# A change to a kernel

A Trainium2 kernel in Tile. Each change is traced through the code before it is run; then its result is given, and at the end why.

## The inputs

From the reference program:

~~~python
D_MODEL = 1024
BATCH = 1
SEQ = 512
DEPTH = 1
CONV_DIM = D_MODEL
CONV_KERNEL = 31
SSM_EXPAND = 2
SSM_DIM = SSM_EXPAND * D_MODEL
SSM_HEAD_DIM = 64
SSM_HEADS = SSM_DIM // SSM_HEAD_DIM
SSM_GROUPS = 4
SSM_STATE = 128
SSM_CONV = 4
SSM_CHUNK = 128
SSM_BC = 2 * SSM_GROUPS * SSM_STATE
FFN_DIM = 2816
FFN_CONV = 3
DN_ALPHA = (2 * DEPTH) ** 0.25
DN_BETA = (8 * DEPTH) ** -0.25
LN_EPS = 1e-5
RMS_EPS = 1e-5
IN_SIZES = (2 * CONV_DIM, SSM_DIM, SSM_DIM + SSM_BC, SSM_HEADS, D_MODEL, D_MODEL)
IN_DIM = sum(IN_SIZES)
DEPTH_2 = 2
N_META = 16
MIX_WIDTH = D_MODEL
ATTN_WIDTH = MIX_WIDTH // 2
CONV_WIDTH = MIX_WIDTH - ATTN_WIDTH
HEAD_DIM = 64
N_Q_HEADS = ATTN_WIDTH // HEAD_DIM
N_KV_HEADS = 2
GROUP = N_Q_HEADS // N_KV_HEADS
KV_WIDTH = N_KV_HEADS * HEAD_DIM
CONV_GROUPS = 8
CONV_K = 3
WINDOW = 128
BLOCK = 128
LEAD_PAD = BLOCK - N_META
ROPE_THETA = 500000.0
ROT_DIM = HEAD_DIM // 4
D_FF = 4 * D_MODEL
IN_WIDTH = ATTN_WIDTH + 2 * KV_WIDTH + 3 * CONV_WIDTH
def setup_inputs(seed=0):
    out = dict(first_inputs(seed))
    for name, value in second_inputs(seed + 1).items():
        if name != "x":
            out[name + "_2"] = value
    return out
def setup_inputs(seed=0):
    import zlib
    import numpy as np
    out = dict(_drawn_inputs(seed))
    spreads = {}
    factors = {'conv_dw_b': 4.177,
     'conv_ln_g': 3.74,
     'conv_ln_b': 7.72,
     'ssm_conv_b': 6.191,
     'ssm_d': 6.994,
     'ssm_norm_w': 3.715,
     'ffn_dw_b': 6.411,
     'sinks_2': 8.0}
    for name, (base, spread) in spreads.items():
        noise = np.random.default_rng([zlib.crc32(name.encode()), seed]).standard_normal(out[name].shape)
        drawn = base * np.exp(spread * noise) if base else spread * noise
        out[name] = __import__('jax').numpy.asarray(drawn.astype(out[name].dtype))
    for name, factor in factors.items():
        out[name] = (out[name] * factor).astype(out[name].dtype)
    return out
~~~

## The kernel

This version passes the check below. Parts that the changes do not touch are left out, as marked.

~~~python
from contextlib import ExitStack
import numpy as np
import concourse.bass as bass
import concourse.tile as tile
from concourse import mybir
from concourse._compat import with_exitstack
F32 = mybir.dt.float32
F32R = mybir.dt.float32r
BF16 = mybir.dt.bfloat16
I32 = mybir.dt.int32
AF = mybir.ActivationFunctionType
ALU = mybir.AluOpType
AX = mybir.AxisListType
PSUM = bass.MemoryType.PSUM
ALPHA = float(2.0 ** 0.25)
SHUF = list(range(8, 16)) + list(range(0, 8)) + list(range(16, 32))
VEC = [
    ("ln_in_g", 0, 8), ("ln_in_b", 0, 8), ("conv_dw_w", 0, 248), ("conv_dw_b", 0, 8),
    ("conv_ln_g", 0, 8), ("conv_ln_b", 0, 8), ("ssm_conv_w", 0, 96), ("ssm_conv_b", 0, 24),
    ("ssm_norm_w", 0, 16), ("ssm_d", 0, 16), ("ssm_dt_bias", 0, 1), ("ssm_a_log", 0, 1),
    ("ln1_g", 0, 8), ("ln1_b", 0, 8), ("ffn_dw_w", 0, 132), ("ffn_dw_b", 0, 44),
    ("ln2_g", 0, 8), ("ln2_b", 0, 8),
# ... lines 23 to 27 left out
VOFF = {}
NV = 0
# ... lines 30 to 32 left out
C_ID, C_ONE, C_MEAN, C_LAST = 0, 128, 256, 384
C_COS, C_SIN = 512, 512 + 528
NC32 = 512 + 2 * 528
B_ID, B_SSD, B_ATT, B_SEL = 0, 128, 640, 1152
# ... lines 37 to 39 left out
SEGX = [(16, 256, 128, 2), (272, 256, 128, 2)]
CH = 16
NBLK = 8 * 72 + 64 + 128 + 64 + 8 * 44 + 22 * 12 + 2 * (8 * 18 + 64 + 8 * 32 + 32 * 8 + 16 * 4)
NCHUNK = (NBLK + CH - 1) // CH
class Weights:
    def __init__(self, g, src, order):
        self.g, self.src, self.order = g, src, order
        self.raw, self.units, self.held = {}, {}, set()
        self.loaded = self.done = 0
    def hold(self, skip, n):
        u = (len(self.order) + 7) // 8 + skip
        assert u >= self.done, (u, self.done)
        self.held |= set(range(u, u + n))
    def _ahead(self, unit):
        g, nc = self.g, self.g.nc
        while self.loaded < min(NCHUNK, unit // 2 + 2):
            c = self.loaded
            r = g.wraw.tile([128, 2, 8, 128], F32, tag="raw", name="raw")
            nc.sync.dma_start(r, self.src[c].rearrange("p (u k m) -> p u k m", u=2, k=8))
            self.raw[c] = r
            self.loaded += 1
        while self.done < min(2 * NCHUNK, unit + AHEAD):
            u = self.done
            if u in self.held:
                hi, lo = (g.A("wheld").rearrange("p a b -> p (a b)")[:, 0:1024]
                          .rearrange("p (k m) -> p k m", k=8) for _ in range(2))
            else:
                hi = g.whi.tile([128, 8, 128], F32R, tag="whi", name="whi")
                lo = g.wlo.tile([128, 8, 128], F32R, tag="wlo", name="wlo")
            r = self.raw[u // 2][:, u % 2]
            g.act_copy(hi, r)
            g.tt(lo, r, hi.bitcast(F32), op=ALU.subtract)
            self.units[u] = (hi, lo)
            self.done += 1
    def take(self, desc):
        n = len(self.order)
        assert n < NBLK
        if n % 8 == 0:
            self._ahead(n // 8)
            self.units.pop(n // 8 - 1, None)
        self.order.append(desc)
        hi, lo = self.units[n // 8]
        return hi[:, n % 8], lo[:, n % 8]
class Gen:
    pass
@with_exitstack
def block_kernel(ctx, tc, xin, meta, wst, wdt, vec, c32, c16, out, order):
# ... lines 87 to 89 left out
    pool = lambda n, b, **k: ctx.enter_context(tc.tile_pool(name=n, bufs=b, **k))
    const = pool("const", 1)
    g.wraw, g.whi, g.wlo = pool("wraw", 2), pool("whi", NW), pool("wlo", NW)
    pa, pf, sm = pool("pa", NA), pool("pf", NF), pool("sm", 6)
    pp = pool("pp", 8, space=PSUM)
    ws = Weights(g, wst, order)
    ctx.enter_context(tc.manual_schedule())
    def A(name, dt=F32R):
        return pa.tile([128, 2, 528], dt, tag="A", name=name)
    def F(name, dt=F32):
        return pf.tile([128, 528], dt, tag="F", name=name)
    def PM(name="pm"):
        return pp.tile([128, 512], F32, tag="p", name=name)
    def PX(name="px"):
        return pp.tile([128, 512], F32, tag="p", name=name)
    def S(shape, name, dt=F32):
        return sm.tile(shape, dt, tag=name, name=name)
    clk = {"pe": 0.0, "dve": 0.0, "act": 0.0}
    free = lambda ap: int(np.prod(ap.shape[1:]))
    def tt(o, a, b, op):
        clk["dve"] += 0.07 + 1.04e-3 * free(o)
        return nc.vector.tensor_tensor(o, a, b, op=op)
    def stt(o, a, c, b, op0, op1):
        clk["dve"] += 0.07 + 1.04e-3 * free(o)
        return nc.vector.scalar_tensor_tensor(o, a, c, b, op0=op0, op1=op1)
    def ts(o, a, c, d, **k):
        clk["dve"] += 0.07 + 0.52e-3 * free(o)
        return nc.vector.tensor_scalar(o, a, c, d, **k)
    def act(o, a, f, **k):
        clk["act"] += 0.2 + 0.833e-3 * free(o)
        return nc.scalar.activation(o, a, f, **k)
    def acopy(o, a):
        clk["act"] += 0.2 + 0.833e-3 * free(o)
        return nc.scalar.copy(o, a)
    def mmul(o, a, b, start, stop):
        n = free(b)
        clk["pe"] += 0.85e-3 * max(n, 64) * 2 if b.dtype == F32 else (0.42e-3 * n if n >= 256 else 0.21)
        r = nc.tensor.matmul(o, a, b, start=start, stop=stop)
        if g.mark:
            MARKS.append((r.ins.name, g.mark))
            g.mark = None
        return r
    def transpose(o, a, i):
        clk["pe"] += 0.11
        return nc.tensor.transpose(o, a, i)
    g.tt, g.act_copy, g.A = tt, acopy, A
    g.mark = None
    def mark(x):
        g.mark = x
    tasks, fill = [], []
    clk["tick"] = 0.0
    def start(gen, rate=None):
        t = [gen, rate, 0.0, 0.0]
        tasks.append(t)
        return t
    def step(t):
        try:
            t[3] = clk["pe"] + (next(t[0]) or 0.0)
            return True
        except StopIteration:
            if t in tasks:
                tasks.remove(t)
            return False
    def finish(t):
        while step(t):
            pass
    def tick():
        dt = clk["pe"] - clk["tick"]
        if dt < 1.2:
            return
        clk["tick"] = clk["pe"]
        clk["dve"] = max(clk["dve"], clk["pe"] - 5.0)
        for t in list(tasks):
            if t[1] is None:
                n = 0
                while clk["dve"] < clk["pe"] + 0.5 and n < 3 and clk["pe"] >= t[3] and step(t):
                    n += 1
                continue
            t[2] = min(t[2] + t[1] * dt, 2.0)
            while t[2] >= 1.0 and clk["pe"] >= t[3]:
                t[2] -= 1.0
                if not step(t):
                    break
        while fill and clk["dve"] < clk["pe"] - 0.5:
            was = clk["dve"]
            if not step(fill[0]):
                fill.pop(0)
            elif clk["dve"] == was:
                break
    cc = const.tile([128, C_COS], F32, tag="cc", name="cc")
    cb16 = const.tile([128, NC16], BF16, tag="cb16", name="cb16")
    vv = const.tile([128, NV], F32, tag="vv", name="vv")
    xr = []
    for i in range(4):
        t = A(f"xr{i}", F32)
        nc.sync.dma_start(t.rearrange("p a b -> p (a b)")[:, 0:1024], xin[i * 128:(i + 1) * 128, :])
        xr.append(t.rearrange("p a b -> p (a b)")[:, 0:1024])
        if i == 0:
            nc.scalar.dma_start(cc, c32[:, 0:C_COS])
            nc.scalar.dma_start(vv, vec)
            nc.scalar.dma_start(cb16, c16)
    ident, ones, mean, last = (cc[:, o:o + 128] for o in (C_ID, C_ONE, C_MEAN, C_LAST))
    identb = cb16[:, B_ID:B_ID + 128]
    mask_ssd = cb16[:, B_SSD:B_SSD + 512]
    mask_att = cb16[:, B_ATT:B_ATT + 512].rearrange("p (r k) -> p r k", r=2)
    sel = cb16[:, B_SEL:B_SEL + 32]
    def V(name, i=0, l=0):
        o = VOFF[name, l] + i
        return vv[:, o:o + 1]
    for name, n in (("conv_dw_w", 248), ("conv_ln_g", 8), ("conv_ln_b", 8), ("ssm_conv_w", 96),
                    ("ssm_conv_b", 24), ("ffn_dw_w", 66), ("ffn_dw_b", 22)):
        o = VOFF[name, 0]
        ts(vv[:, o:o + n], vv[:, o:o + n], 0.5, None, op0=ALU.mult)
    H = V
    def rsqrt(v, p, n):
        y, t = S([128, 4], "rs_y"), S([128, 4], "rs_t")
        y, t = y[:p, :n], t[:p, :n]
        ts(t.bitcast(I32), v.bitcast(I32), 1, None, op0=ALU.logical_shift_right)
        ts(y.bitcast(I32), t.bitcast(I32), -1.0, 1597463007.0, op0=ALU.mult, op1=ALU.add)
        for _ in range(3):
            tt(t, y, y, op=ALU.mult)
            stt(t, t, -0.5, v, op0=ALU.mult, op1=ALU.mult)
            stt(y, t, 1.5, y, op0=ALU.add, op1=ALU.mult)
        return y
    def colsum(acc, tk, nt):
        ps = PX("pcs")
        for j in range(nt):
            mmul(ps[:tk, j:j + 1], acc[:, j * tk:(j + 1) * tk], ones[:, 0:1], start=True, stop=True)
        return ps[:tk, :nt]
    def meansq(acc, tk, nt, width, eps):
        ps = colsum(acc, tk, nt)
        v = S([128, 4], "msv")[:tk, :nt]
        ts(v, ps, 1.0 / width, eps, op0=ALU.mult, op1=ALU.add)
        return v
    def rstd_bcast(acc, tk, nt, width, eps, square=False):
        yield 1.2
        v = meansq(acc, tk, nt, width, eps)
# ... lines 227 to 238 left out
        return ps[:, 0:nt * tk]
    def split(dst, src, lo_src=None):
        acopy(dst[0], src)
        tt(dst[1], src, dst[0].bitcast(F32), op=ALU.subtract)
    def gemm(acts, name, segs, mt, kt0=0):
        pss = [PM() for _ in segs]
        n = len(acts)
        for k in range(n):
            hi, lo = ws.take((name, kt0 + k, mt))
            for p, (c0, cn) in zip(pss, segs):
                mmul(p[:, :cn], hi, acts[k][:, 0, c0:c0 + cn], start=(k == 0), stop=False)
                mmul(p[:, :cn], hi, acts[k][:, 1, c0:c0 + cn], start=False, stop=False)
            for p, (c0, cn) in zip(pss, segs):
                mmul(p[:, :cn], lo, acts[k][:, 0, c0:c0 + cn], start=False, stop=(k == n - 1))
            tick()
        return [p[:, :cn] for p, (c0, cn) in zip(pss, segs)]
    def gemm_ab(acts, name, ms, segs, evac, then=None, kt0=0, first=None, again=False, bank=False):
        n = len(acts)
        blk, pss = {}, {}
# ... lines 258 to 290 left out
        def __init__(self, cn):
            self.t, self.cn, self.n, self.prev = F("sum")[:, :cn], cn, 0, None
        def square(self, x):
            self.flush()
            if self.n == 0:
                act(self.t, x, AF.Square)
            else:
                self.prev = F("sq")[:, :self.cn]
                act(self.prev, x, AF.Square)
            self.n += 1
        def flush(self):
            if self.prev is not None:
                tt(self.t, self.t, self.prev, op=ALU.add)
                self.prev = None
            return self.t
    ALL = [(0, 512)]
    def layer_norm(tiles, seg, cb, acc=None):
        c0, cn, tk, nt = seg
        sl = slice(c0, c0 + cn)
        if acc is None:
            acc = F("lnacc")[:, :cn]
            tt(acc, tiles[0][:, sl], tiles[1][:, sl], op=ALU.add)
            for i in range(2, 8):
                tt(acc, acc, tiles[i][:, sl], op=ALU.add)
                yield
        yield 1.2
        mu = PX("pmu")[:, :cn]
        mmul(mu, mean, acc, start=True, stop=True)
        yield 0.6
        sq = Sum(cn)
        for i in range(8):
            x = tiles[i][:, sl]
            tt(x, x, mu, op=ALU.subtract)
            sq.square(x)
            yield
        sq.flush()
        r = yield from rstd_bcast(sq.t, tk, nt, 1024, 1e-5)
        for i in range(8):
            x = tiles[i][:, sl]
            tt(x, x, r, op=ALU.mult)
            cb(i)
            yield
    def run(gen):
        for _ in gen:
            pass
# ... lines 336 to 353 left out
    xts = []
    for f in range(9):
        if f < 8:
# ... lines 357 to 359 left out
            t = F("xt")[:, 0:512]
            act(t, ps, AF.Identity, scale=V("ln_in_g", f), bias=V("ln_in_b", f))
            xts.append(t)
        if f:
            h_ = hA[f - 1]
            nc.vector.tensor_copy(h_[:, 0, 0:512], xts[f - 1])
            tt(h_[:, 1, 0:512], xts[f - 1], h_[:, 0, 0:512].bitcast(F32), op=ALU.subtract)
    vts, cts = {}, {}
    def conv31():
        for i in range(8):
            while i not in vts:
                yield
            v = vts[i]
            if i % 2 == 0:
                ct = A(f"c{i}", F32)
            c = cts[i] = ct[:, i % 2, 0:512]
            act(c, v, AF.Identity, scale=H("conv_dw_w", i * 31 + 30), bias=V("conv_dw_b", i))
            for j in range(29, -1, -1):
                s = 30 - j
                stt(c[:, s:], v[:, :512 - s], H("conv_dw_w", i * 31 + j), c[:, s:],
                    op0=ALU.mult, op1=ALU.add)
                yield
            del vts[i]
    mark("glu")
    conv = [conv31(), 1.0, 0.0, 0.0]
    for i in range(8):
        pa_, = gemm(hA, "w_in", ALL, i)
        pg_, = gemm(hA, "w_in", ALL, 8 + i)
        if i % 2 == 0:
            v_t = A(f"v{i}", F32)
        v = v_t[:, i % 2, 0:512]
        act(v, pg_, AF.Tanh, scale=0.5)
        stt(v, v, 1.0, pa_, op0=ALU.add, op1=ALU.mult)
        vts[i] = v
        if i == 0:
            fill.append(conv)
    DT = {}
    def time_steps():
        raw = A("wdt", F32).rearrange("p a b -> p (a b)")[:, 0:1024]
        nc.scalar.dma_start(raw, wdt)
        wh, wl = (A(f"wdt{j}").rearrange("p a b -> p (a b)")[:, 0:1024] for j in range(2))
        split((wh, wl), raw)
        ps = PM("pdt")
        for k in range(8):
            sl = slice(k * 128, (k + 1) * 128)
            mmul(ps, wh[:, sl], hA[k][:, 0, 0:512], start=(k == 0), stop=False)
            mmul(ps, wh[:, sl], hA[k][:, 1, 0:512], start=False, stop=False)
            mmul(ps, wl[:, sl], hA[k][:, 0, 0:512], start=False, stop=(k == 7))
        yield
        x = F("dtx")[:, 0:512]
# ... lines 410 to 414 left out
        act(e, e, AF.Exp, scale=-1.0)
# ... lines 416 to 426 left out
        tt(u, u, s, op=ALU.mult)
        ts(x, x, 0.0, None, op0=ALU.max)
        stt(x, u, 2.0, x, op0=ALU.mult, op1=ALU.add)
        ah = S([128, 1], "ahead")
        act(ah, V("ssm_a_log"), AF.Exp)
        ts(s, x, ah, -1.0, op0=ALU.mult, op1=ALU.mult)
        nc.vector.memset(e, 0.0)
        for c in range(4):
            nc.vector.tensor_tensor_scan(u[:, c * 128:(c + 1) * 128], s[:, c * 128:(c + 1) * 128],
                                         e[:, c * 128:(c + 1) * 128], 0.0, op0=ALU.add, op1=ALU.add)
        yield
        ahl = F("ahl", BF16)[:, 0:512]
        nc.vector.memset(ahl[96:128], 0.0)
        for p in range(3):
            q = slice(32 * p, 32 * p + 32)
            if p:
                acopy(s[q], u[q])
            for j in range(p):
                acopy(ahl[q], s[q])
                tt(s[q], s[q], ahl[q], op=ALU.subtract)
            acopy(ahl[q], s[q] if p else u[q])
        acopy(x[32:64], u[32:64])
        yield
        tok = A("tok", F32).rearrange("p a b -> p (a b)")[:, 0:640].rearrange("p (i c h) -> p i c h", i=5, c=4)
        dtT, nacs, dtds, cd, tmp = (tok[:, i] for i in range(5))
        pt = PX("pdt2")
        for c in range(4):
            transpose(pt[:, c * 64:(c + 1) * 64], x[:64, c * 128:(c + 1) * 128], ident[:64, :64])
        pv = pt[:, 0:256].rearrange("p (c h) -> p c h", c=4)
        nc.vector.tensor_copy(dtT, pv[:, :, 0:32])
        ts(nacs, pv[:, :, 32:64], -1.0, None, op0=ALU.mult)
        pl = PX("plast")
        mmul(pl[:, 0:128], last, nacs.rearrange("p c h -> p (c h)"), start=True, stop=True)
        plv = pl[:, 0:128].rearrange("p (c h) -> p c h", c=4)
        act(cd, plv, AF.Exp, scale=-1.0)
        tt(tmp, nacs, plv, op=ALU.subtract)
        act(tmp, tmp, AF.Exp)
        tt(dtds, dtT, tmp, op=ALU.mult)
        DT["t"] = ahl, dtT, nacs, dtds, cd
    XG, YN = {}, {}
    def xbc_tile(m, dst):
        ps, = gemm(hA, "w_in", ALL, 32 + m)
        act(dst, ps, AF.Identity, scale=H("ssm_conv_w", m * 4 + 3), bias=H("ssm_conv_b", m))
        for j in (2, 1, 0):
            s = 3 - j
            stt(dst[:, s:], ps[:, :512 - s], H("ssm_conv_w", m * 4 + j), dst[:, s:],
                op0=ALU.mult, op1=ALU.add)
        th = F("th")[:, 0:512]
        act(th, dst, AF.Tanh)
        stt(dst, th, 1.0, dst, op0=ALU.add, op1=ALU.mult)
    def ssd_in(gr):
        bc = A(f"bc{gr}", F32)
        xbc_tile(16 + gr, bc[:, 0, 0:512])
        xbc_tile(20 + gr, bc[:, 1, 0:512])
        xs = [A(f"x{gr}_{j}", F32) for j in range(2)]
        for j in range(4):
            xbc_tile(4 * gr + j, xs[j // 2][:, j % 2, 0:512])
        XG[gr] = (bc, xs)
    def ssd_core(gr):
        ahl, dtT, nacs, dtds, cd = DT["t"]
# ... lines 487 to 492 left out
        cbs = F("cbs")[:, 0:512]
# ... lines 494 to 497 left out
        btok = F("btok")[:, 0:384]
        acopy(btok, pbt[:, 0:384])
        pend = []
        def flush():
            while pend:
                pend.pop(0)()
        for hf in range(2):
            X = xs_[hf]
# ... lines 506 to 535 left out
            for t in range(2):
# ... lines 537 to 549 left out
                for r in range(2):
# ... lines 551 to 559 left out
                    tt(dec, dec, cbs, op=ALU.mult)
                    def products(t=t, r=r, py=py, dec=dec, e=e, xt=xt, X=X, hf=hf):
                        hc = 64 * (2 * t + r)
                        for c in range(4):
                            sl = slice(c * 128, (c + 1) * 128)
                            mmul(py[64 * r:64 * r + 64, sl], xt[:, c, hc:hc + 64], dec[:, sl],
                                 start=True, stop=True)
                        if r:
                            x_ = X[:, t, 0:512]
                            stt(x_, x_, V("ssm_d", 4 * gr + 2 * hf + t), py, op0=ALU.mult, op1=ALU.add)
                            tt(x_[:, 128:512], x_[:, 128:512], e, op=ALU.add)
# ... lines 571 to 573 left out
    def ssd_gate(gr):
        _, xs_ = XG.pop(gr)
        acc = F("zacc")[:, 0:512]
        for j in range(4):
            ps, = gemm(hA, "w_in", ALL, 16 + 4 * gr + j)
            y = xs_[j // 2][:, j % 2, 0:512]
            th = F("zth")[:, 0:512]
            act(th, ps, AF.Tanh, scale=0.5)
            stt(th, th, 1.0, ps, op0=ALU.add, op1=ALU.mult)
            stt(y, th, 0.5, y, op0=ALU.mult, op1=ALU.mult)
            if j == 0:
                act(acc, y, AF.Square)
            else:
                sq = F("sq")[:, 0:512]
                act(sq, y, AF.Square)
                tt(acc, acc, sq, op=ALU.add)
        return start(ssd_norm(gr, acc, xs_), 0.8)
    def ssd_norm(gr, acc, xs_):
        r = yield from rstd_bcast(acc, 128, 4, 512, 1e-5)
        for j in range(4):
            y = xs_[j // 2][:, j % 2, 0:512]
            stt(y, y, V("ssm_norm_w", 4 * gr + j), r, op0=ALU.mult, op1=ALU.mult)
            yn = A(f"yn{gr}_{j}")
            split((yn[:, 0, 0:512], yn[:, 1, 0:512]), y)
            YN[4 * gr + j] = yn
            yield
    CN = {}
    def conv_norm():
        def cb(i):
            x = cts[i]
            w = F("cw")[:, 0:512]
            act(w, x, AF.Identity, scale=H("conv_ln_g", i), bias=H("conv_ln_b", i))
            act(x, x, AF.Tanh, scale=H("conv_ln_g", i), bias=H("conv_ln_b", i))
            stt(x, x, 1.0, w, op0=ALU.add, op1=ALU.mult)
            CN[i] = A(f"cn{i}")
            split((CN[i][:, 0, 0:512], CN[i][:, 1, 0:512]), x)
            del cts[i]
        yield from layer_norm([cts[i] for i in range(8)], (0, 512, 128, 4), cb)
    gate = {}
    def gate_tile(which, m):
        pg, = gemm(hA, "w_in", ALL, 56 + 8 * which + m)
        if which == 1:
            t = F("gb")[:, 0:512]
        else:
            if m % 2 == 0:
                gate["t"] = A(f"ga{m}", F32)
            t = gate["t"][:, m % 2, 0:512]
        act(t, pg, AF.Tanh, scale=0.5)
        gate[which, m] = t
    part = {}
    def ssm_out(half, m):
        ps, = gemm([YN[8 * half + k] for k in range(8)], "w_ssm_out", ALL, m, kt0=8 * half)
        if half == 0:
            if m % 2 == 0:
                part["t"] = A(f"part{m}", F32)
            part[m] = part["t"][:, m % 2, 0:512]
            acopy(part[m], ps)
        else:
            t = gate.pop((1, m))
            tt(part[m], part[m], ps, op=ALU.add)
            stt(part[m], t, 1.0, part[m], op0=ALU.add, op1=ALU.mult)
    mix = []
    def conv_out(m):
        ps, = gemm([CN[k] for k in range(8)], "w_conv_out", ALL, m)
        t = gate.pop((0, m))
        stt(t, t, 1.0, ps, op0=ALU.add, op1=ALU.mult)
        tt(t, t, part[m], op=ALU.add)
        x = A(f"mix{m}")
        act(x[:, 0, 0:512], t, AF.Copy, scale=0.5)
        stt(x[:, 1, 0:512], t, 0.5, x[:, 0, 0:512].bitcast(F32), op0=ALU.mult, op1=ALU.subtract)
        mix.append(x)
    mark("C0")
    t = start(time_steps(), 0.5)
    step(t)
    ssd_in(0)
    finish(t)
    t = start(ssd_core(0), 0.45)
    mark("C1")
    ssd_in(1)
    finish(t)
    mark("z0")
    ssd_gate(0)
    t = start(ssd_core(1), 0.45)
    mark("C2")
    ssd_in(2)
    finish(t)
# ... lines 660 to 670 left out
    ssd_gate(2)
    mark("C3")
    ssd_in(3)
    t = start(ssd_core(3), 0.45)
    mark("ga")
    for m in range(2, 8):
        gate_tile(0, m)
    finish(t)
    mark("z3")
    n = ssd_gate(3)
    mark("gb01")
    finish(conv)
    gate_tile(1, 0)
    gate_tile(1, 1)
    finish(n)
    t = start(conv_norm(), 0.4)
    mark("ssm1")
    for m in range(8):
        if m < 6:
            gate_tile(1, m + 2)
        ssm_out(1, m)
    finish(t)
    mark("conv_out")
    ws.hold(8, 6)
    for m in range(8):
        conv_out(m)
    RS = {}
# ... lines 698 to 702 left out
        c0, cn = SEG512[si][:2]
# ... lines 704 to 713 left out
    def x_seg(si):
        c0, cn, tk, nt = SEG512[si]
        return 16 + c0, cn, tk, nt
    def ln1(si):
        c0, cn, _, _ = SEG512[si]
        def cb(i):
            x = RS[i][:, 16 + c0:16 + c0 + cn]
            hi, lo = hA[i][:, 0, c0:c0 + cn], hA[i][:, 1, c0:c0 + cn]
            act(hi, x, AF.Identity, scale=V("ln1_g", i), bias=V("ln1_b", i))
            ts(x, x, V("ln1_g", i), V("ln1_b", i), op0=ALU.mult, op1=ALU.add)
            tt(lo, x, hi.bitcast(F32), op=ALU.subtract)
        yield
        yield from layer_norm([RS[i] for i in range(8)], x_seg(si), cb, RS["acc", si])
# ... lines 727 to 731 left out
    def conv3(dst, ps, m):
        act(dst, ps, AF.Identity, scale=V("ffn_dw_w", m * 3 + 2), bias=V("ffn_dw_b", m))
        for j in (1, 0):
            s = 2 - j
            stt(dst[:, s:], ps[:, :512 - s], V("ffn_dw_w", m * 3 + j), dst[:, s:],
                op0=ALU.mult, op1=ALU.add)
# ... lines 738 to 758 left out
    for m in ms[6:]:
        ps, = gemm(hA, "w_ffn_up", ALL, m)
        up_evac(m, 1, ps)
    def pre_tile(i, nxt, sl, sq):
        gain, l, dst = nxt["gain"], nxt["layer"], nxt["acts"]
        x, hi, lo = h[i][:, sl], dst[i][:, 0, sl], dst[i][:, 1, sl]
        act(hi, x, AF.Copy, scale=V(gain, i, l))
        stt(lo, x, V(gain, i, l), hi.bitcast(F32), op0=ALU.mult, op1=ALU.subtract)
        sq.square(x)
    def pre_scale(sq, seg, nxt):
        c0, cn, tk, nt = seg
        sq.flush()
        ps = yield from rstd_bcast(sq.t, tk, nt, 1024, 1e-6, nxt["square"])
        acopy(nxt["rb"][:, c0:c0 + cn], ps)
    def ln2(si):
        c0, cn, tk, nt = x_seg(si)
        seg = SEG528[si]
        sl = slice(seg[0], seg[0] + seg[1])
        sq = Sum(264)
        def cb(i):
            ts(h[i][:, c0:c0 + cn], h[i][:, c0:c0 + cn], V("ln2_g", i), V("ln2_b", i),
               op0=ALU.mult, op1=ALU.add)
            if si == 0:
                nc.sync.dma_start(h[i][:, 0:16], meta[:, i * 16:(i + 1) * 16])
            pre_tile(i, pre, sl, sq)
        yield
        yield from layer_norm(h, (c0, cn, tk, nt), cb, RS["acc", si])
        scales.append(start(pre_scale(sq, seg, pre)))
    def post_pre(fs, sums, segs, si, gain, l, nxt):
        c0, cn, tk, nt = segs[si]
        sl = slice(c0, c0 + cn)
        yield
        sums[si].flush()
        r = yield from rstd_bcast(sums[si].t, tk, nt, 1024, 1e-6)
        sq = Sum(cn)
        for i in range(8):
            f = fs[i][:, sl]
            stt(f, f, V(gain, i, l), r, op0=ALU.mult, op1=ALU.mult)
            tt(h[i][:, sl], h[i][:, sl], f, op=ALU.add)
            if nxt is None:
                (nc.sync if i % 2 else nc.scalar).dma_start(out[i, :, c0 - 16:c0 - 16 + cn], h[i][:, sl])
            else:
                pre_tile(i, nxt, sl, sq)
            yield
        if nxt is not None:
            scales.append(start(pre_scale(sq, segs[si], nxt)))
    def normed(ys, gain, l, seg, dst):
        c0, cn, tk, nt = seg
        sl = slice(c0, c0 + cn)
        sq = Sum(cn)
        for i in range(4):
            sq.square(ys[i][:, sl])
# ... lines 811 to 818 left out
    def attention(l, Q, KH, KL, vt, vm, ys, norm, norms, pace):
        def unit(b, i):
            if b == 0:
                q0, nq, k0, nk, j0 = 0, 16, 0, 16, 128
            elif b == 1:
                q0, nq, k0, nk, j0 = 16, 128, 0, 144, 112
            else:
                q0, nq, k0, nk, j0 = 16 + 128 * (b - 1), 128, 16 + 128 * (b - 2), 256, 0
            ps = PX("psc")[:nq, 0:2 * nk].rearrange("p (r k) -> p r k", r=2)
            q = Q[i]
            for j, (a, kk) in enumerate(((0, KH), (1, KH), (0, KL))):
                mmul(ps, q[:, a, q0:q0 + nq], kk[:, :, k0:k0 + nk], start=(j == 0), stop=False)
            mmul(ps, identb[:, :nq], mask_att[:, :, j0:j0 + nk], start=False, stop=True)
            so = VOFF["sinks", l] + 2 * i
            sk = vv[:nq, so:so + 2]
            st = S([128, 6, 2], "att")
            m, nm, es, sm_, den = (st[:nq, j, :] for j in range(5))
            nc.vector.tensor_reduce(m, ps, axis=AX.X, op=ALU.max)
            stt(m, m, 0.125, sk, op0=ALU.mult, op1=ALU.max)
            ts(nm, m, -1.0, None, op0=ALU.mult)
            tt(es, sk, m, op=ALU.subtract)
            p = F("p")[:nq, 0:2 * nk].rearrange("p (r k) -> p r k", r=2)
            for r in range(2):
                act(p[:, r, :], ps[:, r, :], AF.Exp, scale=0.125, bias=nm[:, r:r + 1],
                    accum_out=sm_[:, r:r + 1])
            act(es, es, AF.Exp)
            yield 2.0
            tt(den, sm_, es, op=ALU.add)
            nc.vector.reciprocal(den, den)
            for r in range(2):
                ts(p[:, r, :], p[:, r, :], den[:, r:r + 1], None, op0=ALU.mult)
            yield 2.0
            if b < 2:
                kbs = [(0, 16, vm)] + ([(16, 128, vt[:, 0, :])] if b else [])
            else:
                kbs = [(0, 128, vt[:, b - 2, :]), (128, 128, vt[:, b - 1, :])]
            pt = PX("ppt")
            pT = F("pT")[:, 0:512]
            for j, (o, n, _) in enumerate(kbs):
                for r in range(2):
                    c = (2 * j + r) * 128
                    transpose(pt[:n, c:c + nq], p[:, r, o:o + n], ident[:nq, :nq])
            v3 = lambda t, j, n: t[:n, 256 * j:256 * j + 256].rearrange("p (r q) -> p r q", r=2)[:, :, :nq]
            if b < 2:
                for j, (o, n, _) in enumerate(kbs):
                    acopy(v3(pT, j, n), v3(pt, j, n))
            else:
                acopy(pT, pt)
            yield 1.5
            po = PX("po")
            for j, (o, n, v) in enumerate(kbs):
                for r in range(2):
                    mmul(po[64 * r:64 * r + 64, :nq], v[:n, 64 * r:64 * r + 64],
                         pT[:n, (2 * j + r) * 128:(2 * j + r) * 128 + nq],
                         start=(j == 0), stop=(j == len(kbs) - 1))
            acopy(ys[i][:, q0:q0 + nq], po[:, :nq])
        live = []
        for b in range(0 if l == 0 else 1, 5):
            for i in range(4):
                live.append(start(unit(b, i), 1.0))
                step(live[-1])
                yield 2.5 if b == 0 else pace
                if (b, i) == (3, 0):
                    for t in live[:-1]:
                        finish(t)
                    norms.append(start(norm(0)))
        for t in live:
            finish(t)
        norms.append(start(norm(1)))
    def operand(gain, layer, square):
        return {"gain": gain, "layer": layer, "square": square,
                "acts": [A(f"pre{i}") for i in range(8)], "rb": F("rb")}
# ... lines 891 to 896 left out
    def begin_ln2():
        h.extend(RS[i] for i in range(8))
        pend.append(start(ln2(0)))
    ws.hold(22, 4)
    gemm_ab(ff, "w_ffn_down", range(4, 8), SEG512, residual, begin_ln2, again=True)
    pend.append(start(ln2(1)))
    S528 = [(0, 264), (264, 264)]
    for l in range(2):
        psegs = SEG528 if l == 0 else SEGX
        gsegs = [(c0, cn) for (c0, cn, _, _) in psegs]
        one = S528 if l == 0 else [(16, 512)]
        w_in, w_out, w_up, w_down = (f"{n}{l}" for n in ("w_in_2_", "w_out_2_", "w_up_2_", "w_down_2_"))
        trig = A("trig", F32)
        nc.sync.dma_start(trig.rearrange("p a b -> p (a b)"), c32[:, C_COS:C_COS + 1056])
        cos, sin = trig[:, 0, :], trig[:, 1, :]
        acts, rb = pre["acts"], pre["rb"]
        qkv = {}
        def proj(dst, p, c0, cn):
            tt(dst[:, c0:c0 + cn], p, rb[:, c0:c0 + cn], op=ALU.mult)
        def rope(x, sl):
            sw = F("rsw")
            nc.vector.stream_shuffle(sw[:, sl], x[:, sl], SHUF)
            tt(x[:, sl], x[:, sl], cos[:, sl], op=ALU.mult)
            tt(sw[:, sl], sw[:, sl], sin[:, sl], op=ALU.mult)
            tt(x[:, sl], x[:, sl], sw[:, sl], op=ALU.add)
        KV = {}
        def qkv_done(m):
            x = qkv.pop(m)
            if m == 4:
                rope(x, slice(0, 528))
                KH, KL = KV["k"] = A("KH"), A("KL")
                for K in (KH, KL):
                    nc.vector.memset(K[64:128, 0, :].bitcast(F32), 0.0)
                    nc.vector.memset(K[0:64, 1, :].bitcast(F32), 0.0)
                for r in range(2):
                    ro = slice(64 * r, 64 * r + 64)
                    split((KH[ro, r, :], KL[ro, r, :]), x[ro])
            elif m == 5:
                vt = F("vt")[:, 0:512].rearrange("p (b d) -> p b d", b=4)
                vm = const.tile([16, 128], F32, tag="vm", name="vm")
                KV["v"] = vt, vm
                pt = PX("pvt")
                for b in range(4):
# ... lines 940 to 951 left out
        def qkv_evac(m, si, ps):
            wait.append((m, si, ps))
            if m == 4:
                return
            if m == 5:
                finish(scales.pop(0))
            for m, si, ps in wait:
# ... lines 959 to 961 left out
                if si == 1:
                    qkv_done(m)
            del wait[:]
        mark(f"w_in{l}")
        finish(pend.pop(0))
# ... lines 967 to 980 left out
        sl = slice(one[0][0], 528)
# ... lines 982 to 1006 left out
        def out_evac(m, si, ps):
            c0, cn = gsegs[si]
            acopy(o[m][:, c0:c0 + cn], ps)
            sums[si].square(ps)
# ... lines 1011 to 1017 left out
        acts, rb = pre["acts"], pre["rb"]
# ... lines 1019 to 1024 left out
            def up_evac2(m, si, ps):
                c0, cn = gsegs[si]
                if m not in r2:
                    r2[m] = A(f"r2_{m}")
                x = r2[m]
                t = F("relu")[:, :cn]
                act(t, ps, AF.Relu)
                act(x[:, 0, c0:c0 + cn], t, AF.Square)
                tt(t, t, t, op=ALU.mult)
                tt(x[:, 1, c0:c0 + cn], t, x[:, 0, c0:c0 + cn].bitcast(F32), op=ALU.subtract)
# ... lines 1035 to 1042 left out
            def down_evac(m, si, ps):
                c0, cn = gsegs[si]
                fm = f[m][:, c0:c0 + cn]
                if half == 0:
                    acopy(fm, ps)
                else:
                    tt(fm, fm, ps, op=ALU.add)
                    tt(fm, fm, rb[:, c0:c0 + cn], op=ALU.mult)
                    fsums[si].square(fm)
# ... lines 1052 to 1060 left out
        if l == 0:
            ws.hold(16, 4)
        post = lambda si: pend.append(start(post_pre(f, fsums, psegs, si, "mlp_post_g", l, pre)))
        gemm_ab(ra, w_down, range(4, 8), gsegs, down_evac, lambda: post(0), kt0=16, again=True)
        post(1)
    while pend:
        finish(pend.pop(0))
    assert len(order) == NBLK, (len(order), NBLK)
MARKS = []
NA, NF, NW, AHEAD = 34, 12, 2, 2
def _constants():
    import ml_dtypes
    c = np.zeros((128, NC32), np.float32)
    c[:, C_ID:C_ID + 128] = np.eye(128)
    c[:, C_ONE:C_ONE + 128] = 1.0
    c[:, C_MEAN:C_MEAN + 128] = 1.0 / 1024
    c[127, C_LAST:C_LAST + 128] = 1.0
    pos = np.arange(528, dtype=np.float32)
    inv = np.power(np.float32(500000.0), -np.arange(0, 16, 2, dtype=np.float32) / np.float32(16))
    ang = (pos[:, None] * inv[None, :]).astype(np.float32)
    cos, sin = np.cos(ang).T, np.sin(ang).T
    c[:, C_COS:C_COS + 528] = 1.0
    for r in (0, 64):
        c[r:r + 8, C_COS:C_COS + 528] = cos
        c[r + 8:r + 16, C_COS:C_COS + 528] = cos
        c[r:r + 8, C_SIN:C_SIN + 528] = -sin
        c[r + 8:r + 16, C_SIN:C_SIN + 528] = sin
    b = np.zeros((128, NC16), np.float32)
    b[:, B_ID:B_ID + 128] = np.eye(128)
    s = np.arange(128)
    m = np.where(s[:, None] <= s[None, :], 0.0, -1e30)
    b[:, B_SSD:B_SSD + 512] = np.tile(m, (1, 4))
    for p in range(96):
        b[p, B_SEL + p % 32] = 1.0
    j = np.arange(256)
    m = np.where((j[None, :] <= s[:, None] + 128) & (j[None, :] > s[:, None]), 0.0, -1e30)
    b[:, B_ATT:B_ATT + 512] = np.tile(m, (1, 2))
    return c, b.astype(ml_dtypes.bfloat16)
_PERM = np.concatenate([np.r_[64 * i:64 * i + 64, 64 * (4 + i):64 * (4 + i) + 64] for i in range(4)])
def _vectors(inp):
    v = np.zeros((128, NV), np.float32)
    def put(name, l, a):
        v[:, VOFF[name, l]:VOFF[name, l] + a.shape[1]] = a
# ... lines 1104 to 1113 left out
    for n in ("ssm_dt_bias", "ssm_a_log"):
        put(n, 0, np.tile(inp[n][0], 4)[:, None])
# ... lines 1116 to 1122 left out
    return v
def _stream(inp, order):
    mats = {"w_conv_out": inp["w_conv_out"][0], "w_ssm_out": inp["w_ssm_out"][0],
            "w_o": inp["w_o"][0], "w_ffn_up": inp["w_ffn_up"][0], "w_ffn_down": inp["w_ffn_down"][0]}
# ... lines 1127 to 1139 left out
def _build():
    import concourse.bacc as _bacc
    nc = _bacc.Bacc("TRN2", target_bir_lowering=False, num_devices=1)
    shapes = [("xin", (512, 1024), F32), ("meta", (128, 128), F32), ("wst", (NCHUNK, 128, CH * 128), F32),
              ("wdt", (128, 1024), F32), ("vec", (128, NV), F32), ("c32", (128, NC32), F32),
              ("c16", (128, NC16), BF16)]
    args = [nc.dram_tensor(n, s, d, kind="ExternalInput").ap() for n, s, d in shapes]
    args.append(nc.dram_tensor("out", (8, 128, 512), F32, kind="ExternalOutput").ap())
    order = []
    with tile.TileContext(nc) as tc:
        block_kernel(tc, *args, order)
    return nc, order
def kernel(**inputs):
    from concourse.bass_utils import run_bass_kernel_spmd as _run
    inp = {k: np.asarray(v) for k, v in inputs.items()}
    nc, order = _build()
    c32, c16 = _constants()
    wd = inp["w_in"][0][:, 7168:7200].reshape(8, 128, 32).transpose(1, 0, 2)
    arrays = {
# ... lines 1159 to 1161 left out
        "wdt": np.ascontiguousarray(np.tile(wd, (1, 1, 4)).reshape(128, 1024)),
# ... lines 1163 to 1168 left out
~~~

## The check

Each version is built for the chip and then run in the instruction-level simulator with its race detector on. The run must end, and the outputs must be finite and agree with the reference within bounds. A version can fail by a data race, a semaphore race, a deadlock, NaN or inf, wrong values, a read of memory that it has not written, or a refusal by the build. The simulator fills memory that was never written with NaN and refuses most reads of bytes that still belong to an earlier tile. Tile gives a tile its slot at its first write; tiles of one tag take their slots in the order in which the code first writes them, while other ready work may be reordered; a deadlock over slots is found when the kernel is built. The race detector takes semaphore waits and drains, with what follows from them, as order. Queue order serves between TensorE's matmuls and transposes, except in the row-tile case below; on another engine it does not order a compute instruction's write after an earlier compute instruction's read, whatever the distance. It also counts as data races, when nothing orders them, two engines on one PSUM bank and 32-partition quadrant, reads included; two matmuls from different row tiles of one tiling mode into one bank and quadrant; and two Pool instructions in which different Q7 cores both read or both write the same 16 partitions, the cores being counted from each operand's start partition. A wait on an engine's compute instruction covers its earlier compute instructions. Most reads of SBUF or PSUM bytes last written under another tensor's name are refused, padding included.

## Change 1, to the kernel above

~~~diff
--- before.py
+++ after.py
@@ -55,7 +55,7 @@
         while self.loaded < min(NCHUNK, unit // 2 + 2):
             c = self.loaded
             r = g.wraw.tile([128, 2, 8, 128], F32, tag="raw", name="raw")
-            nc.sync.dma_start(r, self.src[c].rearrange("p (u k m) -> p u k m", u=2, k=8))
+            g.dma(nc.sync, r, self.src[c].rearrange("p (u k m) -> p u k m", u=2, k=8))
             self.raw[c] = r
             self.loaded += 1
         while self.done < min(2 * NCHUNK, unit + AHEAD):
@@ -75,7 +75,8 @@
         n = len(self.order)
         assert n < NBLK
         if n % 8 == 0:
-            self._ahead(n // 8)
+            with self.g.tc.high_priority(offset=PRIO):
+                self._ahead(n // 8)
             self.units.pop(n // 8 - 1, None)
         self.order.append(desc)
         hi, lo = self.units[n // 8]
@@ -90,104 +91,82 @@
     pool = lambda n, b, **k: ctx.enter_context(tc.tile_pool(name=n, bufs=b, **k))
     const = pool("const", 1)
     g.wraw, g.whi, g.wlo = pool("wraw", 2), pool("whi", NW), pool("wlo", NW)
-    pa, pf, sm = pool("pa", NA), pool("pf", NF), pool("sm", 6)
-    pp = pool("pp", 8, space=PSUM)
+    pa, sm = pool("pa", NA), pool("sm", 6)
+    pfs = {t: pool(t, n) for t, n in NF.items()}
+    pm, px = pool("pm", NP, space=PSUM), pool("px", 8 - NP, space=PSUM)
     ws = Weights(g, wst, order)
-    ctx.enter_context(tc.manual_schedule())
     def A(name, dt=F32R):
-        return pa.tile([128, 2, 528], dt, tag="A", name=name)
+        return new(pa, [128, 2, 528], dt, "A", name)
     def F(name, dt=F32):
-        return pf.tile([128, 528], dt, tag="F", name=name)
+        tag = FTAG.get(name, "Fe")
+        return new(pfs[tag], [128, 528], dt, tag, name)
     def PM(name="pm"):
-        return pp.tile([128, 512], F32, tag="p", name=name)
+        return new(pm, [128, 512], F32, "mm", name)
     def PX(name="px"):
-        return pp.tile([128, 512], F32, tag="p", name=name)
+        return new(px, [128, 512], F32, "px", name)
     def S(shape, name, dt=F32):
         return sm.tile(shape, dt, tag=name, name=name)
-    clk = {"pe": 0.0, "dve": 0.0, "act": 0.0}
-    free = lambda ap: int(np.prod(ap.shape[1:]))
+    DEP = mybir.DependencyInfo(mybir.DependencyClass.NoSync, mybir.DependencyReason.DATA)
+    tags, taken, last_in = {}, set(), {}
+    def new(pool_, shape, dt, tag, name):
+        t = pool_.tile(shape, dt, tag=tag, name=name)
+        tags[t.tensor.name] = tag
+        return t
+    def first(r, o):
+        n = o.tensor.name
+        if n in tags and n not in taken:
+            taken.add(n)
+            tag = tags[n]
+            if tag in last_in:
+                tc.add_manual_dep(r.ins, last_in[tag], DEP, reason="slot order")
+            last_in[tag] = r.ins.name
+        return r
     def tt(o, a, b, op):
-        clk["dve"] += 0.07 + 1.04e-3 * free(o)
-        return nc.vector.tensor_tensor(o, a, b, op=op)
+        return first(nc.vector.tensor_tensor(o, a, b, op=op), o)
     def stt(o, a, c, b, op0, op1):
-        clk["dve"] += 0.07 + 1.04e-3 * free(o)
-        return nc.vector.scalar_tensor_tensor(o, a, c, b, op0=op0, op1=op1)
+        return first(nc.vector.scalar_tensor_tensor(o, a, c, b, op0=op0, op1=op1), o)
     def ts(o, a, c, d, **k):
-        clk["dve"] += 0.07 + 0.52e-3 * free(o)
-        return nc.vector.tensor_scalar(o, a, c, d, **k)
+        return first(nc.vector.tensor_scalar(o, a, c, d, **k), o)
     def act(o, a, f, **k):
-        clk["act"] += 0.2 + 0.833e-3 * free(o)
-        return nc.scalar.activation(o, a, f, **k)
+        return first(nc.scalar.activation(o, a, f, **k), o)
     def acopy(o, a):
-        clk["act"] += 0.2 + 0.833e-3 * free(o)
-        return nc.scalar.copy(o, a)
+        return first(nc.scalar.copy(o, a), o)
     def mmul(o, a, b, start, stop):
-        n = free(b)
-        clk["pe"] += 0.85e-3 * max(n, 64) * 2 if b.dtype == F32 else (0.42e-3 * n if n >= 256 else 0.21)
-        r = nc.tensor.matmul(o, a, b, start=start, stop=stop)
+        r = first(nc.tensor.matmul(o, a, b, start=start, stop=stop), o)
         if g.mark:
             MARKS.append((r.ins.name, g.mark))
             g.mark = None
         return r
     def transpose(o, a, i):
-        clk["pe"] += 0.11
-        return nc.tensor.transpose(o, a, i)
+        return first(nc.tensor.transpose(o, a, i), o)
+    def dma(q, o, a):
+        return first(q.dma_start(o, a), o)
+    def memset(o, v):
+        return first(nc.vector.memset(o, v), o)
+    g.dma = dma
     g.tt, g.act_copy, g.A = tt, acopy, A
     g.mark = None
     def mark(x):
         g.mark = x
-    tasks, fill = [], []
-    clk["tick"] = 0.0
     def start(gen, rate=None):
-        t = [gen, rate, 0.0, 0.0]
-        tasks.append(t)
-        return t
-    def step(t):
-        try:
-            t[3] = clk["pe"] + (next(t[0]) or 0.0)
-            return True
-        except StopIteration:
-            if t in tasks:
-                tasks.remove(t)
-            return False
+        for _ in gen:
+            pass
     def finish(t):
-        while step(t):
-            pass
+        pass
     def tick():
-        dt = clk["pe"] - clk["tick"]
-        if dt < 1.2:
-            return
-        clk["tick"] = clk["pe"]
-        clk["dve"] = max(clk["dve"], clk["pe"] - 5.0)
-        for t in list(tasks):
-            if t[1] is None:
-                n = 0
-                while clk["dve"] < clk["pe"] + 0.5 and n < 3 and clk["pe"] >= t[3] and step(t):
-                    n += 1
-                continue
-            t[2] = min(t[2] + t[1] * dt, 2.0)
-            while t[2] >= 1.0 and clk["pe"] >= t[3]:
-                t[2] -= 1.0
-                if not step(t):
-                    break
-        while fill and clk["dve"] < clk["pe"] - 0.5:
-            was = clk["dve"]
-            if not step(fill[0]):
-                fill.pop(0)
-            elif clk["dve"] == was:
-                break
+        pass
     cc = const.tile([128, C_COS], F32, tag="cc", name="cc")
     cb16 = const.tile([128, NC16], BF16, tag="cb16", name="cb16")
     vv = const.tile([128, NV], F32, tag="vv", name="vv")
     xr = []
     for i in range(4):
         t = A(f"xr{i}", F32)
-        nc.sync.dma_start(t.rearrange("p a b -> p (a b)")[:, 0:1024], xin[i * 128:(i + 1) * 128, :])
+        dma(nc.sync, t.rearrange("p a b -> p (a b)")[:, 0:1024], xin[i * 128:(i + 1) * 128, :])
         xr.append(t.rearrange("p a b -> p (a b)")[:, 0:1024])
         if i == 0:
-            nc.scalar.dma_start(cc, c32[:, 0:C_COS])
-            nc.scalar.dma_start(vv, vec)
-            nc.scalar.dma_start(cb16, c16)
+            dma(nc.scalar, cc, c32[:, 0:C_COS])
+            dma(nc.scalar, vv, vec)
+            dma(nc.scalar, cb16, c16)
     ident, ones, mean, last = (cc[:, o:o + 128] for o in (C_ID, C_ONE, C_MEAN, C_LAST))
     identb = cb16[:, B_ID:B_ID + 128]
     mask_ssd = cb16[:, B_SSD:B_SSD + 512]
@@ -362,26 +341,20 @@
             xts.append(t)
         if f:
             h_ = hA[f - 1]
-            nc.vector.tensor_copy(h_[:, 0, 0:512], xts[f - 1])
+            first(nc.vector.tensor_copy(h_[:, 0, 0:512], xts[f - 1]), h_)
             tt(h_[:, 1, 0:512], xts[f - 1], h_[:, 0, 0:512].bitcast(F32), op=ALU.subtract)
     vts, cts = {}, {}
-    def conv31():
-        for i in range(8):
-            while i not in vts:
-                yield
-            v = vts[i]
-            if i % 2 == 0:
-                ct = A(f"c{i}", F32)
-            c = cts[i] = ct[:, i % 2, 0:512]
-            act(c, v, AF.Identity, scale=H("conv_dw_w", i * 31 + 30), bias=V("conv_dw_b", i))
+    def conv31(i):
+        v = vts[i]
+        if i % 2 == 0:
+            cts["t"] = A(f"c{i}", F32)
+        c = cts[i] = cts["t"][:, i % 2, 0:512]
+        act(c, v, AF.Identity, scale=H("conv_dw_w", i * 31 + 30), bias=V("conv_dw_b", i))
+        with tc.high_priority(offset=-CONV):
             for j in range(29, -1, -1):
                 s = 30 - j
                 stt(c[:, s:], v[:, :512 - s], H("conv_dw_w", i * 31 + j), c[:, s:],
                     op0=ALU.mult, op1=ALU.add)
-                yield
-            del vts[i]
-    mark("glu")
-    conv = [conv31(), 1.0, 0.0, 0.0]
     for i in range(8):
         pa_, = gemm(hA, "w_in", ALL, i)
         pg_, = gemm(hA, "w_in", ALL, 8 + i)
@@ -391,12 +364,11 @@
         act(v, pg_, AF.Tanh, scale=0.5)
         stt(v, v, 1.0, pa_, op0=ALU.add, op1=ALU.mult)
         vts[i] = v
-        if i == 0:
-            fill.append(conv)
+        conv31(i)
     DT = {}
     def time_steps():
         raw = A("wdt", F32).rearrange("p a b -> p (a b)")[:, 0:1024]
-        nc.scalar.dma_start(raw, wdt)
+        dma(nc.scalar, raw, wdt)
         wh, wl = (A(f"wdt{j}").rearrange("p a b -> p (a b)")[:, 0:1024] for j in range(2))
         split((wh, wl), raw)
         ps = PM("pdt")
@@ -430,13 +402,13 @@
         ah = S([128, 1], "ahead")
         act(ah, V("ssm_a_log"), AF.Exp)
         ts(s, x, ah, -1.0, op0=ALU.mult, op1=ALU.mult)
-        nc.vector.memset(e, 0.0)
+        memset(e, 0.0)
         for c in range(4):
             nc.vector.tensor_tensor_scan(u[:, c * 128:(c + 1) * 128], s[:, c * 128:(c + 1) * 128],
                                          e[:, c * 128:(c + 1) * 128], 0.0, op0=ALU.add, op1=ALU.add)
         yield
         ahl = F("ahl", BF16)[:, 0:512]
-        nc.vector.memset(ahl[96:128], 0.0)
+        memset(ahl[96:128], 0.0)
         for p in range(3):
             q = slice(32 * p, 32 * p + 32)
             if p:
@@ -453,7 +425,7 @@
         for c in range(4):
             transpose(pt[:, c * 64:(c + 1) * 64], x[:64, c * 128:(c + 1) * 128], ident[:64, :64])
         pv = pt[:, 0:256].rearrange("p (c h) -> p c h", c=4)
-        nc.vector.tensor_copy(dtT, pv[:, :, 0:32])
+        first(nc.vector.tensor_copy(dtT, pv[:, :, 0:32]), dtT)
         ts(nacs, pv[:, :, 32:64], -1.0, None, op0=ALU.mult)
         pl = PX("plast")
         mmul(pl[:, 0:128], last, nacs.rearrange("p c h -> p (c h)"), start=True, stop=True)
@@ -643,8 +615,7 @@
         stt(x[:, 1, 0:512], t, 0.5, x[:, 0, 0:512].bitcast(F32), op0=ALU.mult, op1=ALU.subtract)
         mix.append(x)
     mark("C0")
-    t = start(time_steps(), 0.5)
-    step(t)
+    start(time_steps())
     ssd_in(0)
     finish(t)
     t = start(ssd_core(0), 0.45)
@@ -679,7 +650,6 @@
     mark("z3")
     n = ssd_gate(3)
     mark("gb01")
-    finish(conv)
     gate_tile(1, 0)
     gate_tile(1, 1)
     finish(n)
@@ -779,7 +749,7 @@
             ts(h[i][:, c0:c0 + cn], h[i][:, c0:c0 + cn], V("ln2_g", i), V("ln2_b", i),
                op0=ALU.mult, op1=ALU.add)
             if si == 0:
-                nc.sync.dma_start(h[i][:, 0:16], meta[:, i * 16:(i + 1) * 16])
+                dma(nc.sync, h[i][:, 0:16], meta[:, i * 16:(i + 1) * 16])
             pre_tile(i, pre, sl, sq)
         yield
         yield from layer_norm(h, (c0, cn, tk, nt), cb, RS["acc", si])
@@ -796,7 +766,7 @@
             stt(f, f, V(gain, i, l), r, op0=ALU.mult, op1=ALU.mult)
             tt(h[i][:, sl], h[i][:, sl], f, op=ALU.add)
             if nxt is None:
-                (nc.sync if i % 2 else nc.scalar).dma_start(out[i, :, c0 - 16:c0 - 16 + cn], h[i][:, sl])
+                dma(nc.sync if i % 2 else nc.scalar, out[i, :, c0 - 16:c0 - 16 + cn], h[i][:, sl])
             else:
                 pre_tile(i, nxt, sl, sq)
             yield
@@ -876,7 +846,6 @@
         for b in range(0 if l == 0 else 1, 5):
             for i in range(4):
                 live.append(start(unit(b, i), 1.0))
-                step(live[-1])
                 yield 2.5 if b == 0 else pace
                 if (b, i) == (3, 0):
                     for t in live[:-1]:
@@ -907,7 +876,7 @@
         one = S528 if l == 0 else [(16, 512)]
         w_in, w_out, w_up, w_down = (f"{n}{l}" for n in ("w_in_2_", "w_out_2_", "w_up_2_", "w_down_2_"))
         trig = A("trig", F32)
-        nc.sync.dma_start(trig.rearrange("p a b -> p (a b)"), c32[:, C_COS:C_COS + 1056])
+        dma(nc.sync, trig.rearrange("p a b -> p (a b)"), c32[:, C_COS:C_COS + 1056])
         cos, sin = trig[:, 0, :], trig[:, 1, :]
         acts, rb = pre["acts"], pre["rb"]
         qkv = {}
@@ -915,7 +884,7 @@
             tt(dst[:, c0:c0 + cn], p, rb[:, c0:c0 + cn], op=ALU.mult)
         def rope(x, sl):
             sw = F("rsw")
-            nc.vector.stream_shuffle(sw[:, sl], x[:, sl], SHUF)
+            first(nc.vector.stream_shuffle(sw[:, sl], x[:, sl], SHUF), sw)
             tt(x[:, sl], x[:, sl], cos[:, sl], op=ALU.mult)
             tt(sw[:, sl], sw[:, sl], sin[:, sl], op=ALU.mult)
             tt(x[:, sl], x[:, sl], sw[:, sl], op=ALU.add)
@@ -926,8 +895,8 @@
                 rope(x, slice(0, 528))
                 KH, KL = KV["k"] = A("KH"), A("KL")
                 for K in (KH, KL):
-                    nc.vector.memset(K[64:128, 0, :].bitcast(F32), 0.0)
-                    nc.vector.memset(K[0:64, 1, :].bitcast(F32), 0.0)
+                    memset(K[64:128, 0, :].bitcast(F32), 0.0)
+                    memset(K[0:64, 1, :].bitcast(F32), 0.0)
                 for r in range(2):
                     ro = slice(64 * r, 64 * r + 64)
                     split((KH[ro, r, :], KL[ro, r, :]), x[ro])
@@ -1067,7 +1036,10 @@
         finish(pend.pop(0))
     assert len(order) == NBLK, (len(order), NBLK)
 MARKS = []
-NA, NF, NW, AHEAD = 34, 12, 2, 2
+NA, NW, AHEAD, NP, PRIO, CONV = 33, 2, 1, 4, 400, 3000
+NF = {"Fe": 4, "Fc": 4, "Fs": 6}
+FTAG = {n: "Fc" for n in ("sum", "sq", "diag", "racc", "lnacc", "rb", "cw")}
+FTAG.update({n: "Fs" for n in ("cbs", "btok", "e", "dec", "p", "pT", "vt", "ahl")})
 def _constants():
     import ml_dtypes
     c = np.zeros((128, NC32), np.float32)
~~~

### Trace

1. The hunks in order.
- `_ahead`: the raw load goes through `g.dma`. `take`: `_ahead` runs under `high_priority(offset=PRIO)`.
- Pools: `pf` (12) becomes `Fe` 4, `Fc` 4, `Fs` 6. `pp` (8 banks) becomes `pm` 4 with tag "mm" and `px` 4 with tag "px". `manual_schedule` is gone.
- `new` and `first` chain the first writes of one tag with NoSync edges. `tt`, `stt`, `ts`, `act`, `acopy`, `mmul`, `transpose`, `dma` and `memset` call `first`.
- `start` runs a generator to its end and returns None. `finish` and `tick` do nothing. `step`, `tasks`, `fill` and `clk` are gone.
- `conv31(i)` becomes a plain function whose 30 `stt` run at offset -3000.
- Several direct DMA, memset, copy and shuffle calls are wrapped. `step(live[-1])` and `finish(conv)` are removed.
- Constants: NA 34 to 33, AHEAD 2 to 1, and the new NF, FTAG, NP, PRIO and CONV.

2. Space. An A tile is 2*528*4 = 4224 B and an F tile is 2112 B. Before: 34*4224 + 12*2112 = 168960 B. After: 33*4224 + 14*2112 = 168960 B. The sum is unchanged. PSUM is 4 + 4 = 8 banks.

3. Names. `g.dma = dma` is set inside the kernel before the first `take`, and `self.g.tc` needs `g.tc`, set if anywhere in lines 87 to 89, which are left out; `self.g.nc` has the same origin. `PRIO`, `NP`, `NF`, `FTAG` and `CONV` are module globals read only when the kernel is called. `first` ignores tensors not in `tags`, so the DRAM `out`, `whi` and `const` tiles pass through it. The printed uses of `step` and `clk` are all removed.

4. Does eager `start` read anything not yet made? `start(time_steps())` ends with `DT["t"]` set, before `ssd_core(0)`. `ssd_in(gr)` precedes every printed `ssd_core(gr)`. `conv31(i)` follows `vts[i] = v`. `conv_norm` reads `cts[0]` to `cts[7]`, all made in the GLU loop; the extra key `cts["t"]` is never iterated. `start(conv_norm())` stands before `conv_out`, which reads `CN`. In `attention`, each `unit` now runs whole, and norm(0) comes after b=3, i=0, when columns up to 16+256 = 272 are done and seg 0 needs 264 or 272. Closed for the printed parts.

5. `pend` and `scales` now hold None. `finish(pend.pop(0))` only needs a non-empty list. `begin_ln2` appends one and `ln2(1)` another. `scales` gets one None per segment from `ln2` or `post_pre`, and m == 5 pops one per segment. No index error shows. Whether `gemm_ab` calls `then` after every evacuation of segment 0 is in left-out lines.

6. Weights with AHEAD 1. Unit 0 loads chunks 0 and 1 and builds unit 0. Unit 1 builds unit 1. Unit 2 loads chunk 2 into the slot of chunk 0, whose last readers were the copy and subtract of unit 1, earlier in code. `whi` has 2 slots: unit u needs unit u-2 gone, whose matmuls precede in `gemm`. `hold` asserts `u >= self.done`; a smaller `done` only helps. The last unit is bounded by `2 * NCHUNK`.

7. Slot deadlock, the general rule. First writes per tag go in code order. If the tiles live in code order fit the slots, the earliest pending instruction can always go. If they exceed, progress needs a releasing instruction that is ready without the blocked tile.

8. Tag A, 33 slots. GLU: hA 8, v 1, c up to 4. Before the conv norm: hA 8, c 4, part 4, ga 4, YN 8 = 28. In `cb(i)`, CN grows while c pairs end after odd i. At i=1: 24 + 4 + 2 = 30. At i=7: 24 + 1 + 8 = 33. It fits exactly, on the premise that hidden lines keep no other A tile. `hold(8, 6)` comes later and its 12 tiles start with the unit 8 on: with hA 8 and mix 8 that is 28, plus whatever RS uses.

9. Tag A later: ff, RS and `pre["acts"]`. If ff has 22 tiles, RS 4 and pre 8, the sum is 34 without the hA tiles that are still to be read, when `begin_ln2` runs eagerly between the segments. Does the last pre tile deadlock? Its slot needs an ff tile released, and that release waits for seg-1 matmuls written later in code. Those need ff, weights and "mm" banks, not the blocked A tile, so they are ready work and may be taken ahead. No cycle follows from the printed lines; residual and `gemm_ab` are partly hidden.

10. Tag Fc, 4 slots. In the down phase rb, two `sum` and two pending `sq` could be live: five. The release of the first `sq` is `tt(self.t, self.t, self.prev...)`, which needs only written tiles, no slot, so it is ready. In `post_pre(0)`: old rb, fsum1 and its pending sq, new sum, sq = 5, and the pending sq is again released by a flush that needs no slot. In `pre_scale`: old rb, fsum1, a tile of `rstd_bcast`, new rb = 4, if that function keeps one at a time (hidden). In `conv_norm`: lnacc ends at the mean matmul, then sum, sq, then cw. It fits.

11. Tag Fs, 6 slots. `ahl`, `cbs`, `btok`, `e`, `dec`, `dec` = 6. At the next t a new `e` replaces the flushed first `dec`; a further `dec` could be the seventh if the flush comes after it. The pending `products` then has `py` already first written by r=0 and its `dec` finished, so it is ready and frees `dec` and `e`. Attention uses vt, p and pT, with each unit ending before the next in code.

12. Tag Fe, 4 slots. `time_steps` shows x, e, u and s: four. `gb`: tiles 0 and 1, then m=0 adds tile 2 before `ssm_out(1, 0)` pops one: three at most. `zacc` with `zth` is two. `xt` lags by one: two.

13. PSUM. `gemm` with one segment opens one "mm" bank. `qkv_evac` holds m == 4 until m == 5; with segments in turn that is two banks, with both segments three before the first release at m=5, segment 0. Four suffice. px: a unit needs psc, ppt and po in turn. ssd_core is partly hidden.

14. Races. With `manual_schedule` gone Tile still makes all semaphores from the access history. The NoSync edges add order only; true reuse waits come from tile releases. The Trainium skill says that two engines on one PSUM bank and quadrant collide; each tile owns a bank, and a new owner waits for the old readers. The low priority of the `stt` chain cannot break its RAW order on `c`, and `layer_norm` reads `c` only after it. `first` adds no instruction, so no engine has a new neighbour without tracked operands.

15. First writes and values. Each tile still has the same writers under the same name, memsets of KH, KL and `ahl` included. Arithmetic is unchanged; the 30 taps keep their order. If `bitcast` gave another tensor name, `first` would only miss one link of the chain.

16. Weighing. No certain fault is found. The riskiest point is slot pressure: A at exactly 33 in `cb(7)` and perhaps 34 or more at `begin_ln2`, closed by the readiness of the seg-1 matmuls. A deadlock at build is the main alternative, through hidden tiles. The forecast is a pass.

Verdict before the run: it passes the check (chance of passing: 71 in 100).

### Result

The version passed the check.

## Why change 1 passed

A near version deadlocked:

~~~text
DeadlockException: Deadlock detected!
Tile dec_1358 (needed by I-1359, InstActivation from kernel.py::131) is waiting for a slot of tag 'Fs' of pool 'Fs' (bufs=4); all of that tag's slots are held by ahl_1050, btok_1314, cbs_1308, e_1347.
Tile pm_1679 (needed by I-1686, InstMatmult from kernel.py::135) is waiting for a slot of tag 'mm' of pool 'pm' (bufs=4); all of that tag's slots are held by pm_1529, pm_1567, pm_1605, pm_1643.
Tile whi_1718 (needed by I-1720, InstTensorCopy from kernel.py::133) is waiting for a slot of tag 'whi' (without tag= or offset=, a tile's tag is its name) of pool 'whi' (bufs=2); all of that tag's slots are held by whi_1644, whi_1682.
[cut]
~~~

From that version to this one:

~~~diff
--- before.py
+++ after.py
@@ -1037,6 +1037,6 @@
     assert len(order) == NBLK, (len(order), NBLK)
 MARKS = []
-NA, NW, AHEAD, NP, PRIO, CONV = 34, 2, 2, 4, 400, 3000
-NF = {"Fe": 4, "Fc": 4, "Fs": 4}
+NA, NW, AHEAD, NP, PRIO, CONV = 33, 2, 1, 4, 400, 3000
+NF = {"Fe": 4, "Fc": 4, "Fs": 6}
 FTAG = {n: "Fc" for n in ("sum", "sq", "diag", "racc", "lnacc", "rb", "cw")}
 FTAG.update({n: "Fs" for n in ("cbs", "btok", "e", "dec", "p", "pT", "vt", "ahl")})
~~~

The place that the near version's message names first is the new pool "Fs", used in `ssd_core`. `FTAG` sends `ahl`, `cbs`, `btok`, `e` and `dec` there. `ahl` is kept in `DT["t"]` for every `gr`. `cbs` is read by `tt(dec, dec, cbs, op=ALU.mult)`, and `e` by `tt(x_[:, 128:512], x_[:, 128:512], e, op=ALU.add)`, which follows the matmuls that read `dec`. So `ahl`, `cbs` and `e` cannot be given up before a `dec` exists; the last read of `btok` is left out.

The near version had `"Fs": 4`, and its message names exactly this set: `dec_1358` waits while `ahl_1050`, `btok_1314`, `cbs_1308` and `e_1347` hold all four slots. The passing line has `"Fs": 6`: those four plus two `dec`, one for each `r`, since `products` defers the matmuls that read the first. The rule is in the message and the stated slot behaviour: a first write waits until a slot of its tag is free.

The waits of `pm_1679` and `whi_1718` are likely downstream of this one; the message is cut. Two more F tiles cost 4224 bytes, one A tile, so NA 33 keeps the sum at 168960 bytes. AHEAD also went from 2 to 1; the effect of each edit alone is not run. The kernel before the change drew all F tiles from one pool of 12.

On a chip. No chip run of this version is shown, and a pass in the simulator leaves that open.

The trace in hindsight. The forecast was right.

Step 11 decided it: its "= 6" equals the new size, and the near run shows four is too few. Step 16 nevertheless ranked tag A as the riskiest, at 33 and perhaps 34, while the near run stuck on "Fs".

The recounts hold: 168960 bytes on both sides in step 2, and 33 A tiles at `cb(7)` in step 8. Steps 8 to 13 rested partly on left-out lines, and step 9 on assumed counts ("If ff has 22 tiles"). The pass settles that the build finds no slot deadlock at these sizes, not that those assumed counts are right.

To carry over. When one shared slot pool is split by tag, count for each new tag the tiles that must be live together before any can be released, here `ahl`, `btok`, `cbs`, `e` and then `dec`, and compare that with its `bufs`.
